# A change to a kernel

A Trainium2 kernel in raw Bass. Each change is traced through the code before it is run; then its result is given, and at the end why.

## The inputs

From the reference program:

~~~python
D_MODEL = 1024
BATCH = 1
SEQ = 128
DEPTH = 1
DEC_BATCH = 1
DEC_SEQ = 512
PAST_LEN = 256
GRID_W = 64
ATT_WIDTH = D_MODEL // 2
CONV_WIDTH = D_MODEL - ATT_WIDTH
HEAD_DIM = 64
N_ATT_HEADS = ATT_WIDTH // HEAD_DIM
CONV_K = 3
WIN_ROWS_MAX = 8
WIN_COLS = 16
COL_BLOCK = 16
KEY_SPAN = COL_BLOCK + WIN_COLS
N_COL_BLOCKS = GRID_W // COL_BLOCK
CTX_Q_BLOCK = 128
N_GROUPS = 4
EXPERTS_PER_GROUP = 4
N_EXPERTS = N_GROUPS * EXPERTS_PER_GROUP
TOP_K = 2
D_EXPERT = D_MODEL // 4
ALPHA = (2 * DEPTH) ** 0.25
BETA = (8 * DEPTH) ** -0.25
LN_EPS = 1e-5
NEG_INF = -1e30
kernel_name = "hybrid_natten_shortconv_hmoe_diffusion_step"
_drawn_inputs = setup_inputs
def setup_inputs(seed: int = 0) -> dict:
    key = jax.random.key(seed)
    ks = jax.random.split(key, 22)
    D = D_MODEL
    mix = ATT_WIDTH + CONV_WIDTH
    def nrm(k, shape, s):
        return s * jax.random.normal(k, shape, jnp.float32)
    return {
        "x_prompt": nrm(ks[0], (BATCH, SEQ, D), 1.0),
        "x_sample": nrm(ks[1], (DEC_BATCH, DEC_SEQ, D), 1.0),
        "cache_k": nrm(ks[2], (DEC_BATCH, DEPTH, N_ATT_HEADS, PAST_LEN, HEAD_DIM), 1.0),
        "cache_v": nrm(ks[3], (DEC_BATCH, DEPTH, N_ATT_HEADS, PAST_LEN, HEAD_DIM), 1.0),
        "c": nrm(ks[4], (DEC_BATCH, D), 1.0),
        "c_ctx": nrm(ks[5], (D,), 1.0),
        "w_ada": nrm(ks[6], (DEPTH, D, 6 * D), 0.5 * D ** -0.5),
        "b_ada": nrm(ks[7], (DEPTH, 6 * D), 0.02),
        "w_in": nrm(ks[8], (DEPTH, D, 3 * ATT_WIDTH + 3 * CONV_WIDTH), D ** -0.5),
        "conv_w": nrm(ks[9], (DEPTH, CONV_K, CONV_WIDTH), CONV_K ** -0.5),
        "rpb": nrm(ks[10], (DEPTH, N_ATT_HEADS, 2 * WIN_ROWS_MAX - 1, 2 * WIN_COLS - 1), 0.1),
        "w_out": nrm(ks[11], (DEPTH, mix, D), BETA * mix ** -0.5),
        "ln1_g": 1.0 + nrm(ks[12], (DEPTH, D), 0.02),
        "ln1_b": nrm(ks[13], (DEPTH, D), 0.02),
        "w_router_group": nrm(ks[14], (DEPTH, D, N_GROUPS), D ** -0.5),
        "b_router_group": nrm(ks[15], (DEPTH, N_GROUPS), 0.01),
        "w_router_expert": nrm(ks[16], (DEPTH, D, N_EXPERTS), D ** -0.5),
        "b_router_expert": nrm(ks[17], (DEPTH, N_EXPERTS), 0.01),
        "w_expert_in": nrm(ks[18], (DEPTH, N_EXPERTS, D, 2 * D_EXPERT), D ** -0.5),
        "w_expert_out": nrm(ks[19], (DEPTH, N_EXPERTS, D_EXPERT, D), BETA * D_EXPERT ** -0.5),
        "ln2_g": 1.0 + nrm(ks[20], (DEPTH, D), 0.02),
        "ln2_b": nrm(ks[21], (DEPTH, D), 0.02),
    }
def setup_inputs(seed=0):
    import zlib
    import numpy as np
    out = dict(_drawn_inputs(seed))
    spreads = {}
    factors = {'cache_k': 8.0,
     'cache_v': 6.845,
     'rpb': 64.0,
     'ln1_g': 2.789,
     'b_router_group': 159.06,
     'b_router_expert': 45.259,
     'ln2_g': 25.804,
     'ln2_b': 23.994,
     'ln1_b': 3.844}
    for name, (base, spread) in spreads.items():
        noise = np.random.default_rng([zlib.crc32(name.encode()), seed]).standard_normal(out[name].shape)
        drawn = base * np.exp(spread * noise) if base else spread * noise
        out[name] = __import__('jax').numpy.asarray(drawn.astype(out[name].dtype))
    for name, factor in factors.items():
        out[name] = (out[name] * factor).astype(out[name].dtype)
    return out
~~~

## The kernel

This version passes the check below. Parts that the changes do not touch are left out, as marked.

~~~python
import concourse.bass as bass
from concourse import mybir
from contextlib import ExitStack
def build(nc, ins, outs):
    fp32 = mybir.dt.float32
    fp32r = mybir.dt.float32r
    bf16 = mybir.dt.bfloat16
    i32 = mybir.dt.int32
    ALU = mybir.AluOpType
    ACT = mybir.ActivationFunctionType
    AX = mybir.AxisListType
    NS = ins["x_sample"].shape[1]
    NP = ins["x_prompt"].shape[1]
    D = ins["x_sample"].shape[2]
    TOK = NS + NP
    P = 128
    KD = D // P
    NT = TOK // P
    TS = NS // P
    HEADS, PAST, DH = ins["cache_k"].shape[2:]
    AW = HEADS * DH
    HP = HEADS // 2
    GRID = 64
    ROWS = NS // GRID
    NB, CB, SPAN = 4, 16, 32
    KEY0 = [0, 8, 24, 32]
    KIND = [2, 1, 1, 0]
    LOC = ROWS * SPAN
    NE = ins["w_expert_in"].shape[1]
# ... lines 30 to 32 left out
    CH = 512
# ... lines 34 to 37 left out
    MORE = (2 * TOK) // CAP
# ... lines 39 to 41 left out
    RPW = 64
    DR = 2 * ROWS - 1
    TW = DR * SPAN
    NR = 24
# ... lines 46 to 62 left out
    with ctx:
# ... lines 64 to 69 left out
        w_hi = sb("w_hi", [P, 2, KD * CH], fp32r)
        w_lo = sb("w_lo", [P, 2, KD * CH], fp32r)
        raw = sb("raw", [P, 2, KD * CH])
        g1 = sb("g1", [P, NT * D])
# ... lines 74 to 86 left out
        PS = ctx.enter_context(nc.psum_tensor("PS", [P, 8, 512], fp32))
# ... lines 88 to 103 left out
        h2_dram = dram("h2_rows", (TOK, D))
        y_dram = dram("expert_rows", (SLOTS, D))
# ... lines 106 to 120 left out
        mod_row = uni[:, 9300:9300 + 2 * CH].rearrange("p (b n) -> p b n", b=2)
# ... lines 122 to 131 left out
        gate_a = raw[:, 1, 0:2 * D].rearrange("p (j d) -> p j d", j=2)
        lin_a = raw[:, 1, 2 * D:4 * D].rearrange("p (j d) -> p j d", j=2)
        lin_b = [uni[:, 0:D], uni[:, 2 * D:3 * D]]
        ln1_g = uni[:, 3 * D:4 * D]
        ln1_b = uni[:, 4 * D:5 * D]
        ln_t = [uni[:, 6224:6224 + D], uni[:, 9520:9520 + D]]
        h2_held = [strips(v) for v in (uni[:, D:2 * D], gate_a[:, 1, :], uni[:, 2 * D:3 * D], uni[:, 4 * D:5 * D],
                                       uni[:, 5200:5200 + D])]
        h2_T = uni[:, 10544:10544 + D].rearrange("p (k t) -> p k t", k=KD)
# ... lines 141 to 144 left out
        zeros = uni[:, 8832:8832 + P]
        x1_shift = uni[:, 10240:10240 + D]
        chunk_tok = uni[:, 7920:7920 + 4 * NE].rearrange("p (b c e) -> p b c e", b=2, c=2)
        before = uni[:, 7984:7984 + 2 * NE].rearrange("p (b e) -> p b e", b=2)
        both = uni[:, 8016:8016 + 2 * NE].rearrange("p (b e) -> p b e", b=2)
        at_pos = uni[:, 8048:8048 + 2 * NE].rearrange("p (c e) -> p c e", c=2)
        e_open = uni[:, 8080:8080 + NE]
        g_top = uni[:, 9120:9120 + 8 * NT].rearrange("p (t j) -> p t j", t=NT)
        e_top = uni[:, 9160:9160 + 8 * NT].rearrange("p (t j) -> p t j", t=NT)
        g_at = uni[:, 8176:8184].bitcast(mybir.dt.uint32)
        place = cols[:, 0:2 * NT].rearrange("p (t c) -> p t c", t=NT)
        e_num = cols[:, 10:10 + 2 * NT].rearrange("p (t c) -> p t c", t=NT)
        e_at = cols[:, 20:28].bitcast(mybir.dt.uint32)
        g_num = cols[:, 28:29]
        over_hot = raw[:, 1, 0:2 * NT * P].rearrange("p (i s) -> p i s", i=2 * NT)
        chunk_ge = rt[:, 0:2 * NT * (NE + MORE)].rearrange("p (i c) -> p i c", i=2 * NT)
        over_tok = rt[:, 260:260 + 2 * NT * MORE].rearrange("p (i c) -> p i c", i=2 * NT)
        raw_o = uni[:, 0:2 * 2 * D].rearrange("p (b n) -> p b n", b=2)
        hg = uni[:, 4096:4096 + 2 * D].rearrange("p (b n) -> p b n", b=2)
        y_sb = uni[:, 6144:6144 + 2 * D].rearrange("p (b n) -> p b n", b=2)
        sil = uni[:, 8192:8192 + 3 * DE].rearrange("p (b n) -> p b n", b=3)
        list_s = uni[:, 9480:9480 + NE + MORE].bitcast(i32)
        slot_f = uni[:, 9510:9510 + 2 * NT]
        hgT_hi = act_hi[:, 0:2 * D].rearrange("p (b k t) -> p b k t", b=2, k=KD)
        hgT_lo = act_lo[:, 0:2 * D].rearrange("p (b k t) -> p b k t", b=2, k=KD)
        aT_hi = act_hi[:, 2 * D:2 * D + 4 * P].rearrange("p (b k t) -> p b k t", b=2, k=2)
# ... lines 171 to 176 stand in the diff
        nmax = small[:, 68:84].rearrange("p (b n) -> p b n", b=2)
        rsum = small[:, 8:24].rearrange("p (b n) -> p b n", b=2)
        rinv = small[:, 84:100].rearrange("p (b n) -> p b n", b=2)
        stat = small[:, 32:56].rearrange("p (b n) -> p b n", b=2)
        mv = small[:, 56:60].rearrange("p (b n) -> p b n", b=2)
        rstd = small[:, 60:62]
        std = small[:, 62:64]
        nbias = small[:, 64:66]
        eps = small[:, 66:67]
        w_ada, w_in, w_out = ins["w_ada"][0], ins["w_in"][0], ins["w_out"][0]
        we_in, we_out = ins["w_expert_in"][0], ins["w_expert_out"][0]
        IN_ORDER = [4, 5, 3, 2, 0, 1]
        NW = len(IN_ORDER) + 2
        ADA_COL = [0, 2, 1, 3] + list(range(4, NA))
        STREAM = [("a", 0), ("a", 1), ("w", 0), ("a", 2), ("a", 3), ("a", 4), ("w", 1), ("a", 5), ("w", 2), ("a", 6),
                  ("w", 3), ("a", 7), ("a", 8), ("w", 4), ("a", 9), ("a", 10), ("w", 5), ("a", 11), ("w", 6), ("w", 7)]
        SLOT, NTH, LAST, LOADS = {}, {}, {}, [[], []]
        for c in STREAM:
            b = 1 if c == ("w", NW - 1) or (c[0] == "a" and c[1] not in (0, 3)) else 0
            SLOT[c], LAST[c] = b, (LOADS[b][-1] if LOADS[b] else None)
            LOADS[b].append(c)
            NTH[c] = len(LOADS[b])
        SUM0 = [0, 4, 8, 12, 12 + NT, 16 + NT, 20 + NT]
        E0 = 2 * NW
        s_const = sem("const_loaded")
        s_small = sem("small_rows_loaded")
# ... lines 203 to 294 left out
        s_ohi = sem("expert_out_w_hi_ready")
        s_olo = sem("expert_out_w_lo_ready")
        s_hid = sem("hidden_ready")
# ... lines 298 to 303 left out
        s_ya = sem("expert_rows_copied")
# ... lines 305 to 319 left out
        s_x1 = sem("x1_ready")
# ... lines 321 to 329 left out
        def chunk_src(kind, i):
            w, col = (w_ada, ADA_COL[i]) if kind == "a" else (w_in, IN_ORDER[i]) if i < 6 else (w_out, i - 6)
            return w[:, col * CH:(col + 1) * CH].rearrange("(k p) n -> p k n", p=P)
# ... lines 333 to 336 left out
        def acc_read(eng, i):
            if i < 4:
                eng.wait_ge(s_acc_a, i + 1)
            elif i < 12:
# ... lines 341 to 357 left out
        def _(sp):
# ... lines 359 to 382 left out
            for n in range(NB):
                for j in range(2):
                    src = dap(v_dram, (j * 4 * GRID + KEY0[n]) * AW, [[GRID * AW, 4], [AW, SPAN], [1, AW]])
                    sp.dma_start(vblk[:, 2 * n + j, :], src).then_inc(s_vb, 16)
# ... lines 387 to 391 left out
            sp.dma_start(ln1_g, dap(ins["ln1_g"], 0, [[0, P], [1, D]])).then_inc(s_vec[1], 16)
            sp.dma_start(ln1_b, dap(ins["ln1_b"], 0, [[0, P], [1, D]])).then_inc(s_vec[1], 16)
# ... lines 394 to 402 left out
            def expert_in(e, h):
# ... lines 404 to 412 left out
                src = we_in[e].rearrange("(k p) n -> p k n" if e == 0 else "(p k) n -> p k n", p=P)
                sp.dma_start(raw_slot(slot)[:, 4 * h:4 * h + 4, :], src[:, 4 * h:4 * h + 4, :]).then_inc(s_raw[slot][h], 16)
            def expert_out(e):
# ... lines 416 to 424 left out
                sp.dma_start(raw_o[:, slot, :].rearrange("p (k n) -> p k n", k=2),
# ... lines 426 to 428 left out
            for t in T_ORDER[:-1]:
                sp.dma_start(out_rows(t), dap(ins["ln2_b"], 0, [[0, P], [1, D]])).then_inc(s_pre, 16)
# ... lines 431 to 447 left out
            sp.dma_start(fin_v[:, 2, :], dap(ins["ln2_g"], 0, [[0, P], [1, D]])).then_inc(s_fv, 16)
            sp.dma_start(x1_shift, dap(ins["ln1_b"], 0, [[0, P], [1, D]])).then_inc(s_x1b, 16)
            sp.dma_start(fin_v[:, 3, :], dap(ins["ln2_b"], 0, [[0, P], [1, D]])).then_inc(s_fv, 16)
            for h in range(2):
                sp.wait_ge(s_fin[NT - 1], h + 1)
                cut_ = slice(h * CH, (h + 1) * CH)
# ... lines 454 to 459 left out
        def _(pool):
# ... lines 461 to 474 left out
            for h in range(HEADS):
                for a in range(3):
                    src = dap(rp_dram, h * DR * RPW + RP0 - CB + 8 * a, [[1, CB], [RPW, DR], [1, SPAN]])
                    pool.dma_start(bias_t[CB * h:CB * h + CB, a, :, :], src).then_inc(s_bt, 16)
# ... lines 479 to 489 left out
            def load_bias(g, a, last_use):
                if g >= 1:
                    pool.wait_ge(s_nm, 2 * (NB * (g - 1) + last_use) + 2)
                for side in range(2):
                    src = dap(bias_dram, (2 * g + side) * CB * 3 * TW + a * TW,
                              [[SPAN, ROWS], [3 * TW, CB], [1, LOC]])
                    pool.dma_start(bias_s[:, side, a, :], src).then_inc(s_bias[a], 16)
# ... lines 497 to 518 left out
            def store_rows(c):
                pool.wait_ge(s_ya, c + 1)
                pool.dma_start(y_dram[c * CAP:(c + 1) * CAP, :], y_sb[:, c % 2, :]).then_inc(s_yst[c % 2], 16)
# ... lines 522 to 529 left out
            with pool.If(more > 0):
                pool.wait_ge(s_lc, 2)
                pool.wait_ge(s_slot, 2)
                with pool.Fori(0, more) as i:
# ... lines 534 to 539 left out
                    pool.wait_ge(s_ya, i + (NE + 1))
                    pool.dma_start(y_dram[bass.ds((i + NE) * CAP, CAP), :], y_sb[:, 1, :]).then_inc(s_ovs, 16)
# ... lines 542 to 557 left out
        def _(act):
            act.wait_ge(s_small, 64)
            nc.scalar.activation(silu_t[96:112, :], rows[96:112, :], ACT.Exp, scale=-1.0).then_inc(s_silu, 1)
            def split_hi(i, halves=(0, 1)):
                if halves[0] == 0 and i >= 2:
                    w_used(act, i - 2)
                for h in halves:
                    raw_full(act, ("w", i), h)
                    half = slice(h * 4 * CH, (h + 1) * 4 * CH)
                    nc.scalar.activation(w_hi[:, i % 2, half], raw[:, SLOT["w", i], half], ACT.Copy).then_inc(s_whi, 1)
            def mod_copy(a):
# ... lines 569 to 571 left out
                nc.scalar.activation(mod_row[:, a % 2, :], PS[:, ada_bank(a), :], ACT.Copy).then_inc(s_ar, 1)
# ... lines 573 to 593 left out
            def q_back(m, r0, r1):
                return bass.AP(tensor=g1, offset=m * TOK + P - 1 - CB * r0,
                               ap=[[NT * D, P], [-CB, r1 - r0], [P, NB], [-1, CB]])
            def evac(i):
# ... lines 598 to 601 left out
                if w == 0:
                    nc.scalar.activation(conv_y[:, m, 1:1 + HALF], PS[:, b, 0:HALF], ACT.Copy)
                    nc.scalar.activation(conv_y[:, m, 1 + HALF:1 + NS], PS[:, b + 1, 0:NS - HALF], ACT.Copy)
                    nc.scalar.activation(conv_y[:, m, 2 + NS:2 + TOK], PS[:, b + 1, NS - HALF:HALF], ACT.Copy).then_inc(s_acc_a, 1)
                elif w == 4:
                    r0 = HALF // GRID
                    nc.scalar.activation(q_back(m, 0, r0), PS[:, b, 0:HALF].rearrange("p (r n c) -> p r n c", n=NB, c=CB),
                                         ACT.Copy, scale=DH ** -0.5)
                    nc.scalar.activation(q_back(m, r0, ROWS), PS[:, b + 1, 0:NS - HALF].rearrange("p (r n c) -> p r n c", n=NB, c=CB),
                                         ACT.Copy, scale=DH ** -0.5)
                    nc.scalar.activation(qT[:, m, NS:TOK], PS[:, b + 1, NS - HALF:HALF], ACT.Copy,
                                         scale=DH ** -0.5).then_inc(s_acc_a, 1)
                elif w == 5:
                    nc.scalar.activation(kT[:, m, 0:HALF], PS[:, b, 0:HALF], ACT.Copy)
                    nc.scalar.activation(kT[:, m, HALF:TOK], PS[:, b + 1, 0:HALF], ACT.Copy).then_inc(s_acc_a, 1)
                else:
# ... lines 618 to 622 left out
                    nc.scalar.activation(stage[:, t % 2, :], PS[:, b, :], ACT.Copy).then_inc(s_acc_a, 1)
# ... lines 624 to 629 left out
            for w in range(6):
# ... lines 631 to 638 left out
                if w == 4:
                    act.wait_ge(s_mrow, 1)
                    nc.scalar.activation(cols[0:64, :], PS[0:64, 7, 0:P], ACT.Copy).then_inc(s_mrs, 1)
                    act.wait_ge(s_mrs, 1)
                    act.dma_start(mod_dram, cols[0:64, :]).then_inc(s_mrd, 16)
            def prompt_k():
                act.wait_ge(s_kp, 1)
                act.wait_ge(s_vout[1], 32)
                nc.scalar.activation(stage[:, 1, :], PS[:, 6, :], ACT.Copy).then_inc(s_kps, 1)
# ... lines 648 to 650 left out
            def conv_hi(m):
# ... lines 652 to 654 left out
                nc.scalar.activation(h_hi[:, 4 + m, 0:NS], conv_o[:, m, 1:1 + NS], ACT.Copy)
                nc.scalar.activation(h_hi[:, 4 + m, NS:TOK], conv_o[:, m, 2 + NS:2 + TOK], ACT.Copy).then_inc(s_chi, 1)
# ... lines 657 to 671 left out
            def copy_pt(v):
# ... lines 673 to 675 left out
                if v % 2 == 0:
                    nc.scalar.activation(uni[:, 9808:9808 + 1024], PS[:, 4:6, :].rearrange("p a n -> p (a n)"), ACT.Copy).then_inc(s_pts, 1)
                else:
                    nc.scalar.activation(prob_T[1][0], PS[:, 4, :], ACT.Copy)
                    nc.scalar.activation(prob_T[1][1], PS[:, 5, :], ACT.Copy).then_inc(s_pts, 1)
            def mix_hi(g):
                act.wait_ge(s_o, NB * (g + 1) if g < HP else NV)
                src = PS[:, 6 + g % 2, :]
                if g < HP:
                    s4 = src.rearrange("p (n r c) -> p n r c", n=NB, r=ROWS)
                    d4 = h_hi[:, g, 0:NS].rearrange("p (r n c) -> p n r c", n=NB, r=ROWS)
                    for n in range(NB):
                        a = nc.scalar.activation(d4[:, n], s4[:, n], ACT.Copy)
                    a.then_inc(s_mhi, 1)
                else:
                    nc.scalar.activation(h_hi[:, 0:HP, NS:TOK], src.rearrange("p (m t) -> p m t", m=HP), ACT.Copy).then_inc(s_mhi, 1)
# ... lines 692 to 706 left out
            def h2_copy(n):
# ... lines 708 to 712 left out
                for i in range(2):
                    if n == NT - 1:
                        act.wait_ge(s_h2t, NT + i)
                    nc.scalar.activation(h2_T[:, 4 * i:4 * i + 4, :], PS[:, 4 + i, :].rearrange("p (k t) -> p k t", k=4),
                                         ACT.Copy).then_inc(s_h2c, 1)
            def root(n):
                act.wait_ge(s_var, n + 1)
                nc.scalar.activation(std[:, n % 2:n % 2 + 1], mv[:, n % 2, 1:2], ACT.Sqrt, bias=eps).then_inc(s_std, 1)
            def normed(n):
                act.wait_ge(s_v, n + 1)
                xt = x1[:, T_ORDER[n], :]
                nc.scalar.activation(xt, xt, ACT.Copy, scale=rstd[:, n % 2:n % 2 + 1]).then_inc(s_xn, 1)
            root(0)
            for n in range(1, NT):
                if n < NT - 1:
                    normed(n - 1)
                    h2_copy(n - 1)
                    root(n)
            def expert_whi(e, h):
                b = e % 2
                if e == 0:
                    act.wait_ge(s_mo0, 1)
                elif e == 1:
                    act.wait_ge(s_mo, NT)
                else:
                    act.wait_ge(s_hid, e - 1)
                act.wait_ge(s_raw[b][h], 16 * (len(LOADS[b]) + e // 2 + 1))
                half = slice(h * 4 * CH, (h + 1) * 4 * CH)
                nc.scalar.activation(w_hi[:, b, half], raw[:, b, half], ACT.Copy).then_inc((s_whi, s_whp)[h], 1)
# ... lines 742 to 750 stand in the diff
                    act.wait_ge(s_hid, c - 1)
                nc.scalar.activation(hgT_hi[:, b, :, :], PS[:, 2:4, :].rearrange("p a (k t) -> p (a k) t", k=4),
                                     ACT.Copy).then_inc(s_ghi, 1)
            def half_tanh(c, b):
                act.wait_ge(s_hid, c + 1)
                nc.scalar.activation(sil[:, 0, :], PS[:, b, 0:DE], ACT.Tanh, scale=0.5).then_inc(s_ex, 1)
            def act_hi_copy(c, b):
                act.wait_ge(s_at, c + 1)
                nc.scalar.activation(aT_hi[:, b, :, :], PS[:, 4, 0:2 * P].rearrange("p (k t) -> p k t", k=2), ACT.Copy).then_inc(s_ahi, 1)
            def y_copy(c):
                b = c % 2
# ... lines 762 to 768 stand in the diff
            expert_whi(0, 1)
            h2_copy(NT - 1)
            act.wait_ge(s_hgt, 1)
            for h in range(2):
                nc.scalar.activation(hgT_hi[:, 0, 4 * h:4 * h + 4, :], PS[:, 2 + h, :].rearrange("p (k t) -> p k t", k=4),
                                     ACT.Copy).then_inc(s_g0h, 1)
            expert_whi(1, 0)
            expert_whi(1, 1)
            act.wait_ge(s_d12, 1)
            nc.scalar.activation(uni[:, 9340:9340 + NG * NT], uni[:, 9340:9340 + NG * NT], ACT.Exp)
            nc.scalar.activation(uni[:, 9360:9360 + NT], uni[:, 9360:9360 + NT], ACT.Exp).then_inc(s_gexp, 1)
            normed(NT - 2)
            normed(NT - 1)
            for c in range(NE):
                if c >= 2:
                    y_copy(c - 2)
                if c >= 1:
                    expert_ohi(c - 1)
                    act_hi_copy(c - 1, (c - 1) % 2)
                if c + 1 < NE:
# ... lines 789 to 800 stand in the diff
                act.wait_ge(s_tab, 1)
                act.wait_ge(s_lt, 1)
                act.wait_ge(s_yst[1], 16 * (NE // 2))
                with act.Fori(0, more) as i:
                    e = act.value_load(over_i[0:1, bass.ds(i + 1, 1)], min_val=0, max_val=NE - 1)
                    act.wait_ge(s_wlo, i + (E0 + NE))
                    act.wait_ge(s_wlp, i + NE)
                    act.wait_ge(s_olo, i + NE)
                    act.dma_start(raw_slot(1), we_in[e].rearrange("(p k) n -> p k n", p=P)).then_inc(s_ovw, 16)
                    act.dma_start(raw_o[:, 1, :].rearrange("p (k n) -> p k n", k=2),
                                  we_out[e].rearrange("(p k) n -> p k n", p=P)).then_inc(s_ovw, 16)
                    act.wait_ge(s_ovw, 32 * i + 32)
                    act.wait_ge(s_hid, i + NE)
                    nc.scalar.activation(w_hi[:, 1, 0:4 * CH], raw[:, 1, 0:4 * CH], ACT.Copy).then_inc(s_whi, 1)
                    nc.scalar.activation(w_hi[:, 1, 4 * CH:8 * CH], raw[:, 1, 4 * CH:8 * CH], ACT.Copy).then_inc(s_whp, 1)
                    act.wait_ge(s_y, i + NE)
                    nc.scalar.activation(wo_hi, raw_o[:, 1, :].rearrange("p (k n) -> p k n", k=2), ACT.Copy).then_inc(s_ohi, 1)
                    gathered_hi(i + NE, 1)
                    half_tanh(i + NE, 1)
                    act_hi_copy(i + NE, 1)
                    act.wait_ge(s_y, i + (NE + 1))
                    nc.scalar.activation(y_sb[:, 1, :], PS[:, 6:8, :].rearrange("p a n -> p (a n)"), ACT.Copy).then_inc(s_ya, 1)
            def weight_rows(n):
                act.wait_ge(s_fy[n], 32)
                y1 = fin_y[:, n, 0, :]
                nc.scalar.activation(y1, y1, ACT.Copy, scale=gates[:, 0, n:n + 1]).then_inc(s_fg, 1)
            def scaled_rows(n):
# ... lines 828 to 830 left out
                nc.scalar.activation(u, u, ACT.Copy, scale=rstd[:, b:b + 1]).then_inc(s_fin[n], 1)
# ... lines 832 to 841 left out
        def _(dve):
# ... lines 843 to 858 left out
            def split_lo(i, halves=(0, 1)):
                for h in halves:
                    half = slice(h * 4 * CH, (h + 1) * 4 * CH)
                    dve.wait_ge(s_whi, 2 * i + h + 1)
                    V.tensor_tensor(w_lo[:, i % 2, half], raw[:, SLOT["w", i], half], w_hi[:, i % 2, half].bitcast(fp32),
                                    ALU.subtract).then_inc(s_wlo, 1)
            def mod_columns(u):
                dve.wait_ge(s_at0, 2 * u + 2)
                src = PS[:, 1 + 6 * u, 0:32].rearrange("p (v u s j) -> p v u s j", v=2, u=2, s=4)
                dst = modc[:, 0:16, :].rearrange("p (v u s) j -> p v u s j", v=2, u=2)
                bias = cols[:, 0:16].rearrange("p (v u s) -> p v u s", v=2, u=2)
                V.tensor_tensor(dst[:, :, u], src[:, :, u], bias[:, :, u].unsqueeze(3).to_broadcast([P, 2, 4, 2]),
# ... lines 871 to 960 left out
            def mix_lo(g):
                dve.wait_ge(s_mhi, g + 1)
                src = PS[:, 6 + g % 2, :]
                if g < HP:
                    s4 = src.rearrange("p (n r c) -> p n r c", n=NB, r=ROWS)
# ... lines 966 to 970 left out
                else:
                    V.tensor_tensor(h_lo[:, 0:HP, NS:TOK], src.rearrange("p (m t) -> p m t", m=HP),
# ... lines 973 to 990 left out
            def moments(t_, n):
                b = n % 2
                for j in range(2):
                    a = V.bn_stats(stat[:, b, 6 * j:6 * j + 6], t_[:, j * CH:(j + 1) * CH])
# ... lines 995 to 1000 left out
            def scaled(dst, src, n, g, b_):
                b = n % 2
                link(V.scalar_tensor_tensor(out=dst, in0=src, scalar=mv[:, b, 0:1], in1=g, op0=ALU.subtract, op1=ALU.mult))
# ... lines 1004 to 1033 left out
            def put(n):
                dve.wait_ge(s_pos, n + 1)
                src = PS[:, 1 if n == NT - 1 else 6, 32:32 + NE]
                link(V.tensor_tensor(at_pos, OH[:, n], src.unsqueeze(1).to_broadcast([P, 2, NE]), ALU.mult))
# ... lines 1038 to 1047 left out
            for n, t in enumerate(T_ORDER):
# ... lines 1049 to 1062 left out
                last = n == NT - 1
                for h in range(2 if last else 1):
                    cs = slice(h * CH, (h + 1) * CH) if last else slice(0, D)
                    if last and h == 0:
                        dve.wait_ge(s_mo0, 1)
                        src = PS[:, b, :]
                    else:
                        dve.wait_ge(s_mo, n + 1)
                        src = PS[:, b + 1, :] if last else PS[:, b:b + 2, :].rearrange("p a n -> p (a n)")
                    link(V.tensor_tensor(row[:, cs], src, gate_a[:, j, cs], ALU.mult))
                    a = V.scalar_tensor_tensor(out=row[:, cs], in0=x1[:, t, cs], scalar=ALPHA, in1=row[:, cs],
                                               op0=ALU.mult, op1=ALU.add)
                    if not last:
# ... lines 1076 to 1080 left out
                if last:
# ... lines 1082 to 1086 left out
                    choose(n - 1)
                if last:
                    put(NT - 3)
                if n >= 2:
                    dve.wait_ge(s_xn, n - 1)
                inverse(n)
                m0, sd = mv[:, n % 2, 0:1], rstd[:, n % 2:n % 2 + 1]
                hold = h2_held[n]
                for h in range(2 if last else 1):
                    cs = slice(h * CH, (h + 1) * CH) if last else slice(0, D)
                    ks = hold[:, 4 * h:4 * h + 4, :] if last else hold
                    link(V.scalar_tensor_tensor(out=ks, in0=strips(row[:, cs]), scalar=m0, in1=strips(lin_a[:, j, cs]),
                                                op0=ALU.subtract, op1=ALU.mult))
                    V.scalar_tensor_tensor(out=ks, in0=ks, scalar=sd, in1=strips(lin_b[j][:, cs]), op0=ALU.mult,
                                           op1=ALU.add).then_inc(s_h2, 1)
                if n < NT - 2:
                    times_gain(n)
                if 1 <= n < NT - 2:
                    put(n - 1)
            def expert_wlo(e, b, h):
                if h == 0:
                    dve.wait_ge(s_whi, e + E0 + 1)
                else:
                    dve.wait_ge(s_whp, e + 1)
                half = slice(h * 4 * CH, (h + 1) * 4 * CH)
                V.tensor_tensor(w_lo[:, b, half], raw[:, b, half], w_hi[:, b, half].bitcast(fp32),
# ... lines 1113 to 1119 stand in the diff
                V.tensor_tensor(hgT_lo[:, b, :, :], PS[:, 2:4, :].rearrange("p a (k t) -> p (a k) t", k=4),
                                hgT_hi[:, b, :, :].bitcast(fp32), ALU.subtract).then_inc(s_glo, 1)
            def silu_times_up(c, b):
                dve.wait_ge(s_ex, c + 1)
                V.scalar_tensor_tensor(out=sil[:, 1, :], in0=sil[:, 0, :], scalar=1.0, in1=PS[:, b, 0:DE],
                                       op0=ALU.add, op1=ALU.mult).then_inc(s_sl, 1)
                dve.wait_ge(s_sl, 2 * c + 1)
                if not isinstance(c, int) or c >= 1:
                    dve.wait_ge(s_at, c)
                V.scalar_tensor_tensor(out=sil[:, 2, :], in0=sil[:, 1, :], scalar=0.5, in1=PS[:, b, DE:2 * DE],
                                       op0=ALU.mult, op1=ALU.mult).then_inc(s_sl, 1)
            def act_lo_sub(c, b):
                dve.wait_ge(s_ahi, c + 1)
                V.tensor_tensor(aT_lo[:, b, :, :], PS[:, 4, 0:2 * P].rearrange("p (k t) -> p k t", k=2),
                                aT_hi[:, b, :, :].bitcast(fp32), ALU.subtract).then_inc(s_alo, 1)
            choose(NT - 2)
            choose(NT - 1)
            put(NT - 2)
            put(NT - 1)
            rs = uni[:, 9200:9400]
            gexp = rs[:, 140:140 + NG * NT].rearrange("p (t a) -> p t a", t=NT)
            d12 = rs[:, 160:160 + NT]
            link(V.tensor_tensor(gexp, logits[:, :, 0:NG], g_top[:, :, 0:1].to_broadcast([P, NT, NG]), ALU.subtract))
            V.tensor_tensor(d12, e_top[:, :, 1], e_top[:, :, 0], ALU.subtract).then_inc(s_d12, 1)
            expert_wlo(0, 0, 0)
            for h in range(2):
# ... lines 1146 to 1175 left out
            def chunk_bases():
                steps = [ends, rs[:, 64:64 + NE]]
                src = ov
                for i in range(4):
                    dst, w = steps[(i + 1) % 2], 1 << i
                    link_over(V.tensor_copy(dst[:, 0:w], src[:, 0:w]))
                    link_over(V.tensor_tensor(dst[:, w:NE], src[:, w:NE], src[:, 0:NE - w], ALU.add))
                    src = dst
# ... lines 1184 to 1206 left out
                link_over(V.tensor_tensor(chunk_ge, slot_f.unsqueeze(2).to_broadcast([P, 2 * NT, NC1]),
                                     const[:, C_CH + 1:C_CH + 1 + NC1].unsqueeze(1).to_broadcast([P, 2 * NT, NC1]), ALU.is_ge))
                link_over(V.tensor_reduce(slots, chunk_ge, AX.X, ALU.add))
                link_over(V.scalar_tensor_tensor(out=over_at, in0=slots, scalar=-float(CAP), in1=slot_f, op0=ALU.mult, op1=ALU.add))
                link_over(V.tensor_tensor(over_tok, chunk_ge[:, :, NE - 1:NC1 - 1], chunk_ge[:, :, NE:NC1], ALU.subtract))
                over_4 = over_tok.rearrange("p (t c) m -> p t c m", c=2)
                link_over(V.tensor_tensor(over_4, over_4,
                                     const[:, C_TOK:C_TOK + NT].unsqueeze(2).unsqueeze(3).to_broadcast([P, NT, 2, MORE]), ALU.mult))
                V.tensor_tensor(over_hot, const[:, C_COL:C_COL + P].unsqueeze(1).to_broadcast([P, 2 * NT, P]),
                                over_at.unsqueeze(2).to_broadcast([P, 2 * NT, P]), ALU.is_equal).then_inc(s_hot, 1)
            def overflow_table():
                over_f = rs[:, 121:121 + MORE]
                le = rt[:, 360:360 + MORE * NE].rearrange("p (i e) -> p i e", i=MORE)
                link_over(V.tensor_tensor(le, ends.unsqueeze(1).to_broadcast([P, MORE, NE]),
                                          const[:, C_IOTA:C_IOTA + MORE].unsqueeze(2).to_broadcast([P, MORE, NE]), ALU.is_le))
                link_over(V.tensor_reduce(over_f, le, AX.X, ALU.add))
                link_over(V.tensor_scalar(over_f, over_f, float(NE - 1), None, ALU.min))
                V.tensor_copy(over_i[:, 1:1 + MORE], over_f).then_inc(s_tab, 1)
            LATER = {1: chunk_count, 2: token_slots, 3: token_gates}
            for c in range(NE):
                if c in LATER:
                    LATER[c]()
                if c >= 1:
                    expert_olo(c - 1, (c - 1) % 2)
                    act_lo_sub(c - 1, (c - 1) % 2)
                if c + 1 < NE:
# ... lines 1233 to 1242 stand in the diff
                chunk_bases()
                far_slots()
                overflow_hots()
                overflow_table()
                dve.wait_ge(s_lt, 1)
                V.tensor_scalar(list_s[:, NE:NE + MORE], PS[:, 5, 0:MORE], AWAY, None, ALU.add).then_inc(s_lc, 1)
                with dve.Fori(0, more) as i:
                    expert_wlo(i + NE, 1, 0)
                    expert_wlo(i + NE, 1, 1)
                    expert_olo(i + NE, 1)
                    gathered_lo(i + NE, 1)
                    silu_times_up(i + NE, 1)
                    act_lo_sub(i + NE, 1)
            def add_rows(n):
                dve.wait_ge(s_fg, n + 1)
                y1, y2 = fin_y[:, n, 0, :], fin_y[:, n, 1, :]
                V.scalar_tensor_tensor(out=y1, in0=y2, scalar=gates[:, 1, n:n + 1], in1=y1,
                                       op0=ALU.mult, op1=ALU.add).then_inc(s_fs, 1)
            def gate_rows(n):
                dve.wait_ge(s_fs, n + 1)
                y1 = fin_y[:, n, 0, :]
                V.tensor_tensor(y1, y1, fin_v[:, cond_of(T_ORDER[n]), :], ALU.mult).then_inc(s_fm, 1)
            def sums(n):
                b = (NT + n) % 2
                dve.wait_ge(s_fz, n + 1)
                for j in range(2):
# ... lines 1269 to 1271 left out
            def centred(n):
                b = (NT + n) % 2
                z = PS[:, 2 * (n % 3):2 * (n % 3) + 2, :].rearrange("p a n -> p (a n)")
                for h in range(2 if n == NT - 1 else 1):
                    c = slice(h * CH, (h + 1) * CH) if n == NT - 1 else slice(0, D)
# ... lines 1277 to 1303 left out
        def _(pe):
            T = nc.tensor
            def three(out, lh, ll, rh, rl, first, last):
                T.matmul(out, lh, rh, start=first, stop=False)
                T.matmul(out, lh, rl, start=False, stop=False)
                return T.matmul(out, ll, rh, start=False, stop=last)
# ... lines 1310 to 1338 left out
            def project(w, m, ks=range(KD)):
                wh, wl = w_slot(w_hi, w), w_slot(w_lo, w)
# ... lines 1341 to 1343 left out
                for k in ks:
# ... lines 1345 to 1355 left out
                    for h in range(2):
                        out = PS[:, 2 * (i % 2) + h, 0:HALF]
                        sl = slice(h * HALF, (h + 1) * HALF)
                        mm = T.matmul(out, b, h_hi[:, k, sl], start=False, stop=l)
                if l:
                    mm.then_inc(s_acc, 1)
# ... lines 1362 to 1380 left out
            def project_v(t):
                wh, wl = w_slot(w_hi, 3), w_slot(w_lo, 3)
# ... lines 1383 to 1385 left out
                for k in range(KD):
                    if t == 0 and k % 4 == 0:
                        pe.wait_ge(s_wlo, 6 + k // 4 + 1)
                    mm = three(PS[:, 2 * (i % 2), :], h_hi[:, k, ts], h_lo[:, k, ts], wh[:, k, :], wl[:, k, :], k == 0, k == KD - 1)
                mm.then_inc(s_acc, 1)
            for w in range(6):
# ... lines 1392 to 1405 left out
                if w == 4:
                    pe.wait_ge(s_ck, 32)
                    pe.wait_ge(s_ar, NA)
                    for m in range(HP):
                        for j in range(2):
                            mm = T.transpose(PS[:, 4 + m // 2, (2 * (m % 2) + j) * P:(2 * (m % 2) + j + 1) * P],
                                             ck_nat[:, j, m * P:(m + 1) * P], ident)
                    mm.then_inc(s_ckt, 1)
            def scores(v):
# ... lines 1415 to 1417 left out
                if v < PAIRS:
# ... lines 1419 to 1423 left out
                    for r in (0, DH):
                        q = qT[r:r + DH, g, n * P:(n + 1) * P]
                        mm = T.matmul(PS[:, bank + r // DH, LOC:LOC + PAST], q, ck_T[r:r + DH, g, :], start=True, stop=True)
                else:
                    for j in range(4):
                        for r in (0, DH):
                            mm = T.matmul(PS[:, bank + r // DH, j * P:(j + 1) * P], qT[r:r + DH, j, NS:TOK], kT[r:r + DH, j, NS:TOK],
                                          start=True, stop=True)
                mm.then_inc(s_s, 1)
            def turn(v):
                if v >= 1:
                    pe.wait_ge(s_pts, v)
                for side in range(2):
                    pe.wait_ge(s_pn, 2 * v + side + 1)
                    for j in range(4):
                        mm = T.transpose(PS[:, 4 + side, j * P:(j + 1) * P], prob[:, 2 * (v % 2) + side, j * P:(j + 1) * P],
                                         back if v < PAIRS else ident)
                mm.then_inc(s_pt, 1)
            def values(v):
# ... lines 1443 to 1445 left out
                if v < PAIRS:
# ... lines 1447 to 1449 left out
                    for j in range(4):
                        for side in range(2):
                            h, r = 2 * g + side, side * DH
                            vals = vblk[:, 2 * n + j, h * DH:(h + 1) * DH] if j < 2 else ctx_v[:, j - 2, h * DH:(h + 1) * DH]
                            mm = T.matmul(PS[r:r + DH, 6 + g % 2, n * P:(n + 1) * P], vals, prob_T[v % 2][side][:, j * P:(j + 1) * P],
                                          start=(j == 0), stop=(j == 3))
                else:
                    pe.wait_ge(s_mlo, HP - 1)
                    for j in range(4):
                        for side in range(2):
                            h, r = 2 * j + side, side * DH
                            mm = T.matmul(PS[r:r + DH, 6, j * P:(j + 1) * P], stage[:, 0, h * DH:(h + 1) * DH],
                                          prob_T[v % 2][side][:, j * P:(j + 1) * P], start=True, stop=True)
                mm.then_inc(s_o, 1)
# ... lines 1464 to 1468 left out
            for v in range(NV + 2):
                if v < NV:
                    scores(v)
                if v == 0:
                    for m in range(HP):
                        mm = T.transpose(PS[:, 6, m * P:(m + 1) * P], kT[:, m, NS:TOK], ident)
                    mm.then_inc(s_kp, 1)
# ... lines 1476 to 1479 left out
            def mix_out(n):
# ... lines 1481 to 1484 left out
                for c in range(2):
                    wh, wl = w_slot(w_hi, c), w_slot(w_lo, c)
                    for k in range(KD):
# ... lines 1488 to 1493 left out
                        mm = three(PS[:, 2 * (n % 2) + c, :], h_hi[:, k, ts], h_lo[:, k, ts], wh[:, k, :], wl[:, k, :],
                                   k == 0, k == KD - 1)
                    if n == NT - 1 and c == 0:
                        mm.then_inc(s_mo0, 1)
                mm.then_inc(s_mo, 1)
            def turn_h2(n):
                if n >= 1:
                    pe.wait_ge(s_h2c, 2 * n)
                for h in range(2):
                    if n == NT - 1 or h == 0:
                        pe.wait_ge(s_h2, n + 1 + h)
                    for k in range(4 * h, 4 * h + 4):
                        mm = T.transpose(PS[:, 4 + h, (k % 4) * P:(k % 4 + 1) * P], h2_held[n][:, k, :], ident)
                    if n == NT - 1 or h == 1:
                        mm.then_inc(s_h2t, 1)
            def router(n):
# ... lines 1510 to 1512 left out
                for k in range(KD):
                    if k % 4 == 0:
                        pe.wait_ge(s_h2c, 2 * n + 1 + k // 4)
                    mm = T.matmul(PS[:, 0 if n == NT - 1 else 6, 0:NR], h2_T[:, k, :], wr[:, k, :], start=(k == 0), stop=(k == KD - 1))
                mm.then_inc(s_lg, 1)
            def gather_first(n):
                pe.wait_ge(s_o0, n + 1)
                if n == 0:
                    pe.wait_ge(s_mor, NT - 1)
                    pe.wait_ge(s_zero, 1)
                    for h in range(2):
                        T.matmul(PS[:, 2 + h, :], zeros.bitcast(bf16)[:, 0:P], zeros.bitcast(bf16)[:, 0:1].to_broadcast([P, CH]),
                                 start=True, stop=False)
                for k in range(KD):
                    mm = T.matmul(PS[:, 2 + k // 4, (k % 4) * P:(k % 4 + 1) * P], h2_held[n][:, k, :], hot_0[:, n, :],
                                  start=False, stop=(n == NT - 1 and k % 4 == 3))
                if n == NT - 1:
                    mm.then_inc(s_hgt, 1)
# ... lines 1531 to 1535 left out
            def fill(n):
                pe.wait_ge(s_plr, n + 1)
                for c in range(2):
                    mm = T.matmul(PS[:, 7, 0:NE], slot_hot[:, n % 2, c, :], chunk_tok[:, n % 2, c, :],
                                  start=(n == 0 and c == 0), stop=(n == NT - 1 and c == 1))
                mm.then_inc(s_ls, 1)
# ... lines 1542 to 1565 left out
            def turn_rows(c, b, over=False):
                if over:
                    pe.wait_ge(s_ovg, 16 * (c - NE) + 16)
                else:
                    pe.wait_ge(s_hg[b], 16 * ((c + 1) // 2))
                if isinstance(c, int) and c == 1:
                    pe.wait_ge(s_g0l, 2)
                else:
                    pe.wait_ge(s_glo, c - 1)
                for k in range(KD):
                    mm = T.transpose(PS[:, 2 + k // 4, (k % 4) * P:(k % 4 + 1) * P], hg[:, b, k::KD], ident)
                mm.then_inc(s_hgt, 1)
            def up_half(c, b, h):
                if isinstance(c, int) and c == 0:
                    pe.wait_ge(s_g0l, h + 1)
                if h == 0:
                    pe.wait_ge(s_wlo, c + E0 + 1)
                    if not isinstance(c, int) or c >= 1:
                        pe.wait_ge(s_glo, c)
                    if not isinstance(c, int) or c >= 2:
                        pe.wait_ge(s_sl, 2 * c - 2)
                else:
                    pe.wait_ge(s_wlp, c + 1)
                wh, wl = w_slot(w_hi, b), w_slot(w_lo, b)
                for k in range(4 * h, 4 * h + 4):
                    mm = three(PS[:, b, :], hgT_hi[:, b, k, :], hgT_lo[:, b, k, :], wh[:, k, :], wl[:, k, :], k == 0, k == KD - 1)
                if h == 1:
                    mm.then_inc(s_hid, 1)
# ... lines 1594 to 1605 stand in the diff
                if not isinstance(c, int) or c >= 1:
                    pe.wait_ge(s_alo, c)
                for k in range(2):
                    mm = T.transpose(PS[:, 4, k * P:(k + 1) * P], sil[:, 2, k::2], ident)
                mm.then_inc(s_at, 1)
            def overflow_list():
                pe.wait_ge(s_hot, 1)
                for i in range(2 * NT):
                    mm = T.matmul(PS[:, 5, 0:MORE], over_hot[:, i, :], over_tok[:, i, :], start=(i == 0), stop=(i == 2 * NT - 1))
                mm.then_inc(s_lt, 1)
            up_half(0, 0, 0)
            up_half(0, 0, 1)
            turn_rows(1, 1)
            for c in range(1, NE):
                up_half(c, c % 2, 0)
                if c >= 1:
                    turn_act(c - 1, (c - 1) % 2)
                if c + 1 < NE:
                    turn_rows(c + 1, (c + 1) % 2)
                up_half(c, c % 2, 1)
                if c >= 1:
                    down(c - 1, (c - 1) % 2)
            turn_act(NE - 1, 1)
            down(NE - 1, 1)
# ... lines 1630 to 1635 stand in the diff
                    up_half(i + NE, 1, 1)
                    turn_act(i + NE, 1)
# ... lines 1638 to 1643 stand in the diff
                    T.matmul(PS[:, 2 * (n % 3) + h, :], alpha_id, x1[:, T_ORDER[n], h * CH:(h + 1) * CH], start=True, stop=False)
            def gated(n):
                pe.wait_ge(s_fm, n + 1)
                for h in range(2):
                    mm = T.matmul(PS[:, 2 * (n % 3) + h, :], ident, fin_y[:, n, 0, h * CH:(h + 1) * CH], start=False, stop=True)
                mm.then_inc(s_fz, 1)
            pe.wait_ge(s_aid, 1)
            for n in range(3):
                residual(n)
            for n in range(NT):
                gated(n)
                if 1 <= n and n + 2 < NT:
                    residual(n + 2)
def constants():
    import numpy as np
    P, NE, CAP, NT, MORE, SPAN, CB, NS = 128, 16, 128, 5, 10, 32, 16, 8
    ident = np.eye(P, dtype=np.float32)
    tri = np.triu(np.ones((P, P), np.float32), 1)
    k = np.arange(SPAN)[None, :]
    c = CB - 1 - (np.arange(P) % CB)[:, None]
    masks = []
    for kind in range(3):
        key = k + (32, 8, 0)[kind]
        q = c + (48, 16, 0)[kind]
        lo = np.clip(q - 8, 0, 48)
        masks.append(np.where((key >= lo) & (key < lo + 16), 0.0, -1e30).astype(np.float32))
# ... lines 1670 to 1683 left out
def kernel(**inputs):
# ... lines 1685 to 1693 left out
    for name in _INS + ["const"]:
        a = arrays[f"in_{name}"]
        ins[name] = nc.dram_tensor(f"in_{name}", a.shape, _mybir.dt.from_np(a.dtype), kind="ExternalInput").ap()
# ... lines 1697 to 1701 left out
~~~

## The check

Each version is built for the chip and then run in the instruction-level simulator with its race detector on. The run must end, and the outputs must be finite and agree with the reference within bounds. A version can fail by a data race, a semaphore race, a deadlock, NaN or inf, wrong values, a read of memory that it has not written, or a refusal by the build. The simulator fills memory that was never written with NaN and refuses most reads of bytes that still belong to an earlier tile.

## Change 1, to the kernel above

~~~diff
--- before.py
+++ after.py
@@ -171,6 +171,7 @@
         aT_lo = act_lo[:, 2 * D:2 * D + 4 * P].rearrange("p (b k t) -> p b k t", b=2, k=2)
         wo_hi = act_hi[:, 2560:2560 + 2 * D].rearrange("p (k n) -> p k n", k=2)
         wo_lo = act_lo[:, 2560:2560 + 2 * D].rearrange("p (k n) -> p k n", k=2)
+        wo_last = [t[:, 0, 0:2 * D].rearrange("p (k n) -> p k n", k=2) for t in (w_hi, w_lo)]
         fin_v = raw[:, 0, :].rearrange("p (a d) -> p a d", a=4)
         fin_y = uni[:, 0:NT * 2 * D].rearrange("p (n a d) -> p n a d", n=NT, a=2)
         alpha_id = uni[:, 11264:11264 + P]
@@ -742,9 +743,11 @@
             def expert_ohi(e):
                 b = e % 2
                 act.wait_ge(s_rawo[b], 16 * (e // 2 + 1))
-                if e >= 1:
+                if e == NE - 1:
+                    act.wait_ge(s_hid, NE - 1)
+                elif e >= 1:
                     act.wait_ge(s_y, e)
-                nc.scalar.activation(wo_hi, raw_o[:, b, :].rearrange("p (k n) -> p k n", k=2), ACT.Copy).then_inc(s_ohi, 1)
+                nc.scalar.activation(wo_last[0] if e == NE - 1 else wo_hi, raw_o[:, b, :].rearrange("p (k n) -> p k n", k=2), ACT.Copy).then_inc(s_ohi, 1)
             def gathered_hi(c, b):
                 act.wait_ge(s_hgt, c + 1)
                 if not isinstance(c, int) or c >= 2:
@@ -762,7 +765,8 @@
                 act.wait_ge(s_y, c + 1)
                 if c >= 2:
                     act.wait_ge(s_yst[b], 16 * (c // 2))
-                nc.scalar.activation(y_sb[:, b, :], PS[:, 6:8, :].rearrange("p a n -> p (a n)"), ACT.Copy).then_inc(s_ya, 1)
+                src = PS[:, 2:4, :] if c == NE - 1 else PS[:, 6:8, :]
+                nc.scalar.activation(y_sb[:, b, :], src.rearrange("p a n -> p (a n)"), ACT.Copy).then_inc(s_ya, 1)
             expert_whi(0, 0)
             h2_copy(NT - 2)
             root(NT - 1)
@@ -789,12 +793,13 @@
                     gathered_hi(c + 1, (c + 1) % 2)
                     if c >= 1:
                         expert_whi(c + 1, 1)
+                if c == NE - 1:
+                    expert_ohi(NE - 1)
                 half_tanh(c, c % 2)
                 if c + 2 < NE:
                     expert_whi(c + 2, 0)
+            act_hi_copy(NE - 1, (NE - 1) % 2)
             y_copy(NE - 2)
-            expert_ohi(NE - 1)
-            act_hi_copy(NE - 1, (NE - 1) % 2)
             y_copy(NE - 1)
             more = overflow_chunks(act)
             with act.If(more > 0):
@@ -1113,7 +1118,8 @@
                                 ALU.subtract).then_inc((s_wlo, s_wlp)[h], 1)
             def expert_olo(e, b):
                 dve.wait_ge(s_ohi, e + 1)
-                V.tensor_tensor(wo_lo, raw_o[:, b, :].rearrange("p (k n) -> p k n", k=2), wo_hi.bitcast(fp32),
+                oh, ol = wo_last if isinstance(e, int) and e == NE - 1 else (wo_hi, wo_lo)
+                V.tensor_tensor(ol, raw_o[:, b, :].rearrange("p (k n) -> p k n", k=2), oh.bitcast(fp32),
                                 ALU.subtract).then_inc(s_olo, 1)
             def gathered_lo(c, b):
                 dve.wait_ge(s_ghi, c)
@@ -1233,10 +1239,11 @@
                     gathered_lo(c + 1, (c + 1) % 2)
                     if c >= 1:
                         expert_wlo(c + 1, (c + 1) % 2, 1)
+                if c == NE - 1:
+                    expert_olo(NE - 1, (NE - 1) % 2)
                 silu_times_up(c, c % 2)
                 if c + 2 < NE:
                     expert_wlo(c + 2, c % 2, 0)
-            expert_olo(NE - 1, (NE - 1) % 2)
             act_lo_sub(NE - 1, (NE - 1) % 2)
             more = overflow_chunks(dve)
             with dve.If(more > 0):
@@ -1594,12 +1601,14 @@
             def down(c, b):
                 pe.wait_ge(s_alo, c + 1)
                 pe.wait_ge(s_olo, c + 1)
-                if not isinstance(c, int) or c >= 1:
+                last = isinstance(c, int) and c == NE - 1
+                if not last and (not isinstance(c, int) or c >= 1):
                     pe.wait_ge(s_ya, c)
+                oh, ol = wo_last if last else (wo_hi, wo_lo)
                 for h in range(2):
                     for k in range(2):
-                        mm = three(PS[:, 6 + h, :], aT_hi[:, b, k, :], aT_lo[:, b, k, :], wo_hi[:, k, h * CH:(h + 1) * CH],
-                                   wo_lo[:, k, h * CH:(h + 1) * CH], k == 0, k == 1)
+                        mm = three(PS[:, (2 if last else 6) + h, :], aT_hi[:, b, k, :], aT_lo[:, b, k, :],
+                                   oh[:, k, h * CH:(h + 1) * CH], ol[:, k, h * CH:(h + 1) * CH], k == 0, k == 1)
                 mm.then_inc(s_y, 1)
             def turn_act(c, b):
                 pe.wait_ge(s_sl, 2 * c + 2)
@@ -1630,6 +1639,7 @@
             more = overflow_chunks(pe)
             with pe.If(more > 0):
                 overflow_list()
+                pe.wait_ge(s_ya, NE)
                 with pe.Fori(0, more) as i:
                     turn_rows(i + NE, 1, True)
                     up_half(i + NE, 1, 0)
@@ -1638,6 +1648,8 @@
                     down(i + NE, 1)
             def residual(n):
                 pe.wait_ge(s_x1, n + 1)
+                if n == 1:
+                    pe.wait_ge(s_ya, NE)
                 if n >= 3:
                     pe.wait_ge(s_fu, n - 2)
                 for h in range(2):
~~~

### Trace

**Step 1, the hunks in order.**
- `wo_last`: new views of slot 0, columns 0:2048, of `w_hi` and `w_lo`, shaped [P, 2, 1024].
- `expert_ohi`: for e=15 it waits `s_hid >= 15` instead of `s_y >= 15`, and writes `wo_last[0]`.
- `y_copy`: for c=15 it reads PSUM banks 2,3 instead of 6,7.
- ACT order: `expert_ohi(15)` moves before `half_tanh(15)`; `act_hi_copy(15)` moves before `y_copy(14)`.
- `expert_olo`: for integer 15 it uses `wo_last`.
- DVE order: `expert_olo(15)` moves before `silu_times_up(15)`.
- `down`: for 15 it drops the wait on `s_ya`, writes banks 2,3 and reads `wo_last`.
- PE: `s_ya >= NE` is added before the overflow loop and in `residual(1)`.

**Step 2, operands.** `w_hi` and `w_lo` are declared `fp32r`, [P, 2, KD*CH] = [128, 2, 4096]. The slice 0:2048 splits into k=2, n=1024, matching the `raw_o` view of 2*D=2048. ACT already writes `w_hi` with Copy, and DVE already writes `w_lo` with a subtract taking `.bitcast(fp32)`. The matmul slice `oh[:, k, h*CH:(h+1)*CH]` is 512 columns, one bank. No new memory is allocated. The operands are legal.

**Step 3, is slot 0 free when `expert_ohi(15)` writes it?** Slot 0's last owner is expert 14. `up_half(14, 0, 0)` reads k=0..3, exactly columns 0:2048. `up_half(14, 0, 1)` ends in `mm.then_inc(s_hid, 1)`, the 15th increment (c=0 gives 1). The Trainium skill's TensorE page says matmuls complete in program order, so `act.wait_ge(s_hid, NE - 1)` = 15 covers the reads of both halves. `expert_whi(c + 2, 0)` last fires at c=13 for e=15, slot 1; `expert_whi(14, 1)` ran at c=13. Nothing refills slot 0 later. DVE's read of `w_hi` slot 0 in `expert_wlo(14)` precedes those matmuls through `s_wlo >= c + E0 + 1` and `s_wlp >= c + 1`, so it is ordered too.

For `w_lo`, DVE waits `s_ohi >= 16`. Increments 1 to 15 come from experts 0 to 14, and the 16th follows the `s_hid` wait. The write is ordered after PE's `w_lo` reads. Readers in the overflow loop use slot 1 only, since `up_half(i + NE, 1, ...)` takes b=1.

**Step 4, does `raw_o` arrive?** `expert_ohi(15)` waits `s_rawo[1] >= 16*(7+1)` = 128, the eighth load of slot 1. The waits inside `expert_out` are left out. Slot 1 is freed by `expert_olo(13)`, which DVE runs at c=14, before the new position. Whether the hidden waits ask for something later than `half_tanh(15)` cannot be read; nothing printed calls for it.

**Step 5, can the reordered queues block one another?** ACT at c=15: `y_copy(13)` (s_y 14), `expert_ohi(14)` (s_y 14), `act_hi_copy(14)` (s_at 15), `expert_ohi(15)` (s_hid 15), `half_tanh(15)` (s_hid 16), `act_hi_copy(15)` (s_at 16), `y_copy(14)` (s_y 15), `y_copy(15)` (s_y 16).

PE: `up_half(15,1,0)`, `turn_act(14)` (s_sl 30, s_alo 14), `up_half(15,1,1)` (s_wlp 16), `down(14)` (s_alo 15, s_olo 15, s_ya 14), `turn_act(15)` (s_sl 32, s_alo 15), `down(15)` (s_alo 16, s_olo 16).

DVE: `expert_olo(14)`, `act_lo_sub(14)`, `expert_olo(15)` (s_ohi 16), `silu_times_up(15)` (s_ex 16, s_at 15), `act_lo_sub(15)` (s_ahi 16).

Walking: `y_copy(13)` follows `down(13)`, giving s_ya 14. `turn_act(14)` rests on silu 14 from c=14. s_hid 16 needs s_wlp 16, from `expert_wlo(15,1,1)` at c=14. Then s_ex 16, s_sl 32, `turn_act(15)`, s_at 16, s_ahi 16, s_alo 16, `down(15)`. Since `down(15)` no longer wants s_ya 15, placing `y_copy(14)` after `act_hi_copy(15)` makes no cycle; with the old wait it still would only have been later. Every wait is reachable.

**Step 6, `aT_hi` and `sil` under the new order.** `act_hi_copy(15)` writes slot b=1, last read by `down(13)`. ACT passed `s_y >= 14` in `y_copy(13)`, so the read is over. `aT_lo` slot 1 follows via `s_ahi`. Does `half_tanh(15)` overwrite `sil[:, 0]` while silu 14 reads it? `act_hi_copy(14)` stands ahead of it and waits s_at 15, which follows `s_sl >= 30`. Bank 4: `turn_act(15)` waits s_alo 15, so both copies of turn 14 have been read.

**Step 7, banks 2,3 as target of `down(15)`.** The last earlier writer is `turn_rows(15)` at c=14. Readers are `gathered_hi(15)` and `gathered_lo(15)`. `up_half(15,1,0)` waits `s_glo >= 15`, and `gathered_lo` runs for 1 to 15, with its wait on `s_ghi` in front. Both reads are done. Each of the two banks gets its own `start` at k=0 and `stop` at k=1, so no partial sum is shared.

Banks 6,7 stay with `down(14)`, read by `y_copy(14)`. PE writing 2,3 meanwhile touches different banks, so the collision rule of the Trainium skill's PSUM page is not met.

**Step 8, who writes 2,3 next?** Without overflow: `residual(0)` uses banks 0,1, whose reader silu 15 is covered by s_sl 32. `residual(1)` uses 2*(1%3) = 2,3 and now waits `s_ya >= 16`. The 16th increment is `y_copy(15)`, the last of ACT's in-order copies. `residual(2)` uses 4,5; s_alo 16 covers bank 4.

With overflow: `turn_rows(16)` writes 2,3, after `pe.wait_ge(s_ya, NE)`. `overflow_list` touches bank 5 only and precedes that wait, so ACT's `s_lt` wait is served. ACT reaches `y_copy(15)` before its own `If`, so the wait is met. Overflow's `down(16)` writes 6,7 with `s_ya >= 16`, which also covers `y_copy(14)`.

**Step 9, overflow's use of `wo_hi`.** ACT writes it after `s_y >= i + NE` = 16, past `down(14)`. In `expert_olo` and `down`, `isinstance(c, int)` is false for the loop value, so `wo_hi`/`wo_lo` are chosen on both sides. ACT writes `wo_hi` there too. The sources agree.

**Step 10, stores.** `store_rows(c)` waits `s_ya >= c+1`; copies still increment in order 14, 15. `y_copy(15)` waits `s_yst[1] >= 112`, seven earlier odd stores, so `y_sb` slot 1 is free. `fin_y` covers `raw_o`, but its gathers' waits are left out; the stores of chunks 14 and 15 still follow `down(14)` and `down(15)` respectively.

**Step 11, weighing.** No fault was found in the printed lines. The riskiest access is `down(15)` into banks 2,3 with its later reuse, closed before by `pe.wait_ge(s_glo, c)` and after by the `s_ya >= NE` waits. The overwrite of `w_hi` slot 0 is closed by `s_hid >= 15`. The remainder of doubt is the hidden waits of `expert_out(15)`. The forecast is that it passes.

Verdict before the run: it passes the check (chance of passing: 90 in 100).

### Result

The version passed the check.

## Why change 1 passed

A near version failed with a data race:

~~~text
PsumBankConflict: PSUM bank conflict (core 0): Activation READ(PS) and the earlier PE WRITE(PS) both use PSUM bank 2, partitions 0-31, and nothing orders them: the earlier instruction is PE instruction #2736 and engine Activation is only synchronized with PE instructions through #2733.
Prior Instruction I-5867 :  PE Matmult wait:S[x1_ready]>=2 out=[dt.float32@PS_set+1024:[[4096, 128], [1, 512]]] in=[dt.float32@g1_set:[[5120, 128], [1, 512]], dt.float32@uni_set+11264:[[11600, 128], [1, 128]]] start_tensor_calc=True stop_tensor_calc=False tile_size=(128, 128) tile_position=(0, 0) 
[cut]
~~~

From that version to this one:

~~~diff
--- before.py
+++ after.py
@@ -1649,4 +1649,6 @@
             def residual(n):
                 pe.wait_ge(s_x1, n + 1)
+                if n == 1:
+                    pe.wait_ge(s_ya, NE)
                 if n >= 3:
                     pe.wait_ge(s_fu, n - 2)
~~~

The easiest place to break was the new home of the last product. `down(15)` now writes banks 2 and 3, and `y_copy(15)` reads them through `src = PS[:, 2:4, :] if c == NE - 1 else PS[:, 6:8, :]`. The next PE writer of those banks without overflow is `residual(1)`, whose output is `PS[:, 2 * (n % 3) + h, :]`, that is banks 2 and 3. Its own wait, `s_x1 >= 2`, says nothing of ACT's copy. The added `if n == 1: pe.wait_ge(s_ya, NE)` does: the sixteenth `s_ya` increment is that of `y_copy(15)`.

The near version lacks just those two lines. Its message names a PE matmul waiting `S[x1_ready]>=2`, writing `PS_set+1024` (512-column banks, so bank 2) from `g1_set` and `uni_set+11264`, which is `alpha_id`: `residual(1)`. The Activation read of bank 2 is likely `y_copy(15)`; its own line is cut. The rule, from the message and the PSUM skill page, is that two engines on one bank and quadrant must be ordered.

Before the move, `y_copy(15)` read banks 6 and 7, which no residual writes. On the overflow path the other added `pe.wait_ge(s_ya, NE)` guards `turn_rows(16)`; its absence was not run.

On a chip. No chip run of this version is shown, and a pass in the simulator leaves that open.

The trace in hindsight. The forecast was right. Step 8 decided it: it found `residual(1)` on banks 2 and 3 and the wait for the sixteenth `s_ya` increment, the very lines the near version lacks. Step 5's "`up_half(15,1,1)` (s_wlp 16), `down(14)` (s_alo 15, s_olo 15, s_ya 14), `turn_act(15)`" recounts correctly against the printed waits. Step 3's "`expert_whi(14, 1)` ran at c=13" also recounts: the call takes c+1 with c=13. Steps 4 and 10 rested on the left-out waits of `expert_out` and of the final gathers; the pass settles both for the simulator.

To carry over. When a change moves a last matmul result to other PSUM banks, find the next writer of those banks on every path and check that it waits for the engine that copies the result out, not only for its own inputs.
